# A change to a kernel

A Trainium2 kernel in raw Bass. Each change is traced through the code before it is run; then its result is given, and at the end why.

## The inputs

From the reference program:

~~~python
D_MODEL = 1024
BATCH = 1
SEQ = 512
DEPTH = 2
N_EVEN = (DEPTH + 1) // 2
N_ODD = DEPTH // 2
F32 = jnp.float32
NORM_EPS = 1e-6
D_FF = 2816
CONV_WIDTH = 4
LRU_WIDTH = D_MODEL // 2
LRU_BLOCKS = 8
LRU_BLOCK = LRU_WIDTH // LRU_BLOCKS
LRU_C = 8.0
RWKV_WIDTH = D_MODEL // 2
RWKV_HEADS = 8
RWKV_HEAD_DIM = RWKV_WIDTH // RWKV_HEADS
DECAY_RANK = 64
ICLR_RANK = 64
GATE_RANK = 128
RWKV_GN_EPS = 64e-5
SHIFT_WIDTH = 3 * RWKV_WIDTH + DECAY_RANK + ICLR_RANK + GATE_RANK
AB_IN = 2 * LRU_WIDTH + SHIFT_WIDTH
AB_MIX = LRU_WIDTH + RWKV_WIDTH
DN_HEADS = 8
DN_HEAD_DIM = 128
DN_WIDTH = DN_HEADS * DN_HEAD_DIM
DN_CHUNK = 64
C_IN = 4 * DN_WIDTH + 2 * DN_HEADS
kernel_name = 'hybrid_rglru_rwkv7_gdn_macaron'
~~~

The reference program's inputs, by name, type and shape:

~~~text
x: float32 [1, 512, 1024]
ffn_norm: float32 [2, 2, 1024]
ffn_w_gate: float32 [2, 2, 1024, 2816]
ffn_w_up: float32 [2, 2, 1024, 2816]
ffn_w_down: float32 [2, 2, 2816, 1024]
mix_norm: float32 [2, 1024]
final_norm: float32 [1024]
ab_w_in: float32 [1, 1024, 2816]
lru_conv_w: float32 [1, 4, 512]
lru_conv_b: float32 [1, 512]
lru_gate_a_w: float32 [1, 8, 64, 64]
lru_gate_a_b: float32 [1, 512]
lru_gate_x_w: float32 [1, 8, 64, 64]
lru_gate_x_b: float32 [1, 512]
lru_a_param: float32 [1, 512]
rwkv_mu: float32 [1, 1792]
rwkv_w0: float32 [1, 512]
rwkv_w2: float32 [1, 64, 512]
rwkv_a0: float32 [1, 512]
rwkv_a2: float32 [1, 64, 512]
rwkv_g2: float32 [1, 128, 512]
rwkv_k_k: float32 [1, 512]
rwkv_k_a: float32 [1, 512]
rwkv_r_k: float32 [1, 8, 64]
rwkv_ln_w: float32 [1, 512]
rwkv_ln_b: float32 [1, 512]
ab_w_out: float32 [1, 1024, 1024]
c_w_in: float32 [1, 1024, 4112]
dn_conv_w: float32 [1, 4, 3072]
dn_A_log: float32 [1, 8]
dn_dt_bias: float32 [1, 8]
dn_norm: float32 [1, 128]
c_w_out: float32 [1, 1024, 1024]
~~~

## The kernel

This version passes the check below. Parts that the changes do not touch are left out, as marked.

~~~python
from contextlib import ExitStack, contextmanager
import concourse.bass as bass
import numpy as np
from concourse import mybir
ALU = mybir.AluOpType
ACT = mybir.ActivationFunctionType
F32 = mybir.dt.float32
F32R = mybir.dt.float32r
P = 128
SEQ = 512
D_MODEL = 1024
D_FF = 2816
# ... lines 13 to 32 left out
for _name, _n in [
    ("ffn_norm", 4 * KB), ("mix_norm", 2 * KB), ("final_norm", KB),
    ("lru_conv_w", 16), ("lru_conv_b", 4), ("lru_gate_a_b", 4), ("lru_gate_x_b", 4), ("lru_a_param", 4),
    ("rwkv_mu", 14), ("rwkv_w0", 4), ("rwkv_a0", 4), ("rwkv_k_k", 4), ("rwkv_k_a", 4), ("rwkv_r_k", 4),
# ... lines 37 to 53 left out
class Steps:
    def __init__(self, eng, sem):
        self.eng, self.sem, self.base, self.n = eng, sem, 0, 0
    def inc(self, ins):
        ins.then_inc(self.sem, 1)
        self.n += 1
    def wait(self):
        self.eng.wait_ge(self.sem, self.base + self.n)
    def link(self, ins):
        self.inc(ins)
        self.wait()
# ... lines 65 to 69 left out
def layout(inputs):
# ... lines 71 to 76 left out
    packed = {
# ... lines 78 to 81 left out
        "rwkv_a0": cols(v["rwkv_a0"]), "rwkv_k_k": cols(v["rwkv_k_k"]), "rwkv_k_a": cols(v["rwkv_k_a"]),
# ... lines 83 to 106 left out
def hybrid_trunk_kernel(nc, x, params, const, w_gate, w_up, w_down, ab_in, ab_out, lru_a, lru_x,
# ... lines 108 to 132 left out
    with ExitStack() as ctx:
# ... lines 134 to 140 left out
        Q = 4 * SEQ
        X_AT = 0
        H_AT = X_AT + KB * SEQ
        ACT_AT = H_AT + 2 * KB * SEQ
# ... lines 145 to 170 left out
        def par(name, i=0):
            c = PARAMS[name][0] + i
            return PRM[:, c:c + 1]
# ... lines 174 to 199 left out
        XC, SIG = quad("XC", ACT_AT), quad("SIG", ACT_AT + Q)
        RG, IG = quad("RG", ACT_AT + 2 * Q), quad("IG", ACT_AT + 3 * Q)
        LA, LU = quad("LA", ACT_AT + 4 * Q), quad("LU", ACT_AT + 5 * Q)
        FACTORS = at("FACTORS", ACT_AT + 4 * Q, [P, 7, 4, SEQ])
        CUM, CPRE = quad("CUM", ACT_AT + 6 * Q), FACTORS[:, 0]
# ... lines 205 to 208 left out
        AL, KN, PINV = quad("AL", ACT_AT + 2 * Q), quad("KN", ACT_AT + 3 * Q), quad("PINV", ACT_AT + 5 * Q)
        T2, BV = quad("T2", ACT_AT + Q), quad("BV", ACT_AT + Q)
# ... lines 211 to 264 left out
        p_ready, low_ready, small_mm, low_read = sem("p_ready"), sem("low_ready"), sem("small_mm"), sem("low_read")
        cum_ready, exp_ready, kk_sq = sem("cum_ready"), sem("exp_ready"), sem("kk_sq")
# ... lines 267 to 352 left out
        after_ab = [
# ... lines 354 to 357 left out
            (ya_ready, 4), (ya_hi, 4), (ya_lo, 4), (z_kept, 14), (p_ready, 14), (low_ready, 2), (low_read, 8), (cum_ready, 2),
# ... lines 359 to 455 left out
        def _(pe):
# ... lines 457 to 572 left out
            def mix_out(phase, ready):
                n, c = norm_of[phase], base[phase] + AB_BLOCKS
                def rows_of(m, rows, wait):
                    more = (MORE_HI[:, m - 2], MORE_LO[:, m - 2]) if m in (2, 3) else None
                    unit(BANK[4 + m] if m < 4 else DOWN[m % 2], c + m, 0, (MIX_HI, MIX_LO), rows, rows[0] == 0, rows[-1] == KB - 1,
                         ready=ready if wait else None, at_col=rows[0], done=rows[-1] == KB - 1, weights=more)
# ... lines 579 to 590 left out
            for phase in plan:
# ... lines 592 to 609 left out
                if phase == "ab":
                    n, u0 = norm_of[phase], base[phase]
                    first_two(phase, (ab_bank(0), ab_bank(1)))
                    def aux_free(m):
                        if m in (4, 5):
                            pe.wait_ge(z_read, m - 1)
                        for name, first, count in ((gate_read, 0, 8), (low_read, 8, 8), (ss_max, 16, 4), (tr_read, 20, 4)):
# ... lines 617 to 623 left out
                    for t in range(2, AB_BLOCKS):
# ... lines 625 to 654 left out
                        if t == 20:
                            for b in range(4):
# ... lines 657 to 660 left out
                                pe.matmul(aux_bank(24 + b)[:, :], con("ones_half"), T2[:, b, :],
# ... lines 662 to 664 left out
                    def triangle_product(q, z):
# ... lines 666 to 673 left out
                        for r, a, c in four_ways:
                            cc = slice(c * CHUNK, (c + 1) * CHUNK)
                            mm = pe.matmul(head_block(4 * z + 2, a, c), AL[r, b, cc], CPRE[r, b, cc], start=True, stop=True)
# ... lines 677 to 684 left out
                    def back_product(q, z):
                        b = 2 * q + z
                        pe.wait_ge(mat_ready[z], 4 * q + 3)
                        for r, c in chunk_blocks():
                            cc = slice(c * CHUNK, (c + 1) * CHUNK)
                            mm = pe.matmul(BANK[4 * z + 2][r, cc], AL[r, b, cc], RF[r, b, cc], start=True, stop=True)
# ... lines 691 to 707 left out
                    for q in range(2):
# ... lines 709 to 717 left out
                        else:
# ... lines 719 to 722 left out
                            tokens_turned(4, AL, 0, upper=False, across=False)
# ... lines 724 to 772 left out
                    for c in range(NCHUNK):
# ... lines 774 to 781 left out
                        else:
                            pe.wait_ge(state_ready, c)
                            for b, r in heads_of:
                                mm = pe.matmul(scan_block(b, crossed(r) if b % 2 else r), CPRE[r, b, cc], SH[r, c, b, :], start=True, stop=True)
# ... lines 786 to 1086 left out
        def _(act):
# ... lines 1088 to 1176 left out
            for phase in plan:
# ... lines 1178 to 1227 left out
                if phase == "ab":
                    n, u0 = norm_of[phase], base[phase]
                    def sigmoids(k):
                        for b in range(4):
                            act.wait_ge(gate_mm, 4 * k + b + 1)
                            act.activation((RG, IG)[k][:, b, :], aux_bank(4 * k + b)[:, :], ACT.Sigmoid,
                                           bias=par(("lru_gate_a_b", "lru_gate_x_b")[k], b)).then_inc(gate_read, 1)
                    def decays(b):
                        for k in range(2):
                            m = 2 * b + k
                            act.wait_ge(small_mm, m + 1)
                            act.activation((SIG, AL)[k][:, b, :], aux_bank(8 + m)[:, :], ACT.Sigmoid,
                                           bias=par(("rwkv_w0", "rwkv_a0")[k], b)).then_inc(low_read, 1)
                    def conv_start(t):
                        act.wait_ge(z_read, t + 1)
                        act.activation(XC[:, t, :], PAD[:, t % 2, 3:3 + SEQ], ACT.Identity, scale=par("lru_conv_w", 12 + t),
                                       bias=par("lru_conv_b", t)).then_inc(conv_begun, 1)
                    for t in range(1, AB_BLOCKS):
# ... lines 1246 to 1264 left out
                        if t == 7:
# ... lines 1266 to 1269 left out
                            for b in range(4):
                                step.inc(act.activation(LA[:, b, :], RG[:, b, :], ACT.Exp, scale=LRU_NSCALE[:, b:b + 1]))
                            for b in range(4):
                                step.inc(act.activation(LU[:, b, :], RG[:, b, :], ACT.Tanh, scale=LRU_SCALE[:, b:b + 1]))
                        if t == 8:
# ... lines 1275 to 1277 left out
                            step.wait()
                            act.activation(CUM[:, :, :], LA[:, :, :], ACT.Square).then_inc(lru_sq, 1)
# ... lines 1280 to 1286 left out
                        if t == 10:
                            act.wait_ge(p_ready, 6)
                            for b in range(4):
                                act.activation(KKSQ[:, b, :], KF[:, b, :], ACT.Square, scale=par("rwkv_k_k", b)).then_inc(kk_sq, 1)
# ... lines 1291 to 1296 left out
                        if t == 14:
                            act.wait_ge(cum_ready, 1)
                            act.activation(PINV[:, :, :], CUM[:, :, :], ACT.Exp, scale=DECAY_C).then_inc(exp_ready, 1)
                        if t == 15:
                            act.wait_ge(exp_ready, 1)
                            act.wait_ge(cum_ready, 2)
                            act.activation(CUM[:, :, :], CUM[:, :, :], ACT.Exp, scale=-DECAY_C).then_inc(exp_ready, 1)
                            act.activation(CPRE[:, :, :], CPRE[:, :, :], ACT.Exp, scale=-DECAY_C).then_inc(exp_ready, 1)
# ... lines 1305 to 1326 left out
                if phase == "c":
# ... lines 1328 to 1331 left out
                    def piece():
                        g = next(pieces)
                        t, k = g // 4 - 1, g % 4
                        if k == 0 and 1 <= t < C_BLOCKS:
                            split_hi(u0 + t + 2, 0)
                        if k == 1 and 0 <= t < 24:
                            p, kind, s = t // 6, t % 6 // 2, t % 2
                            act.wait_ge(*c_z(t + 1))
                            if p >= 2:
                                act.wait_ge(*(c_qk_mm, c_out_mm, c_vtr_mm)[kind](2 * (p - 2) + s + 1))
                            act.activation(c_place(t)[:, :], PAD[:, t % 2, 3:3 + SEQ], ACT.Copy,
                                           scale=par("dn_conv_w", 72 + C_ORDER[t])).then_inc(c_tap.sem, 1)
                        u = t - 1
                        if k == 2 and 0 <= u < C_BLOCKS:
                            act.wait_ge(*(c_conv if u < 24 else c_z)(u + 1))
                            if u:
                                act.wait_ge(*c_silu(u))
                            act.activation(TANH[:, :], c_place(u)[:, :] if u < 24 else c_place(u), ACT.Tanh,
                                           scale=0.5).then_inc(c_tanh.sem, 1)
                        v = t - 2
                        if k == 3 and 24 <= v < 30:
                            if v == 24:
                                for s in range(2):
                                    act.wait_ge(*c_out_mm(4 + s + 1))
                            mixed_hi_copy(v - 24)
# ... lines 1357 to 1360 left out
                    def roots(p):
                        if p < 4:
                            act.wait_ge(*c_kn(p + 1))
                            step.inc(act.activation(LNK, KSS, ACT.Ln))
                        if p:
                            act.wait_ge(*c_ov(p))
                            step.inc(act.activation(RN, OV, ACT.Ln))
                        step.wait()
# ... lines 1369 to 1372 left out
                    def heads_back(p):
                        for s in range(2):
                            act.wait_ge(*c_ot_mm(2 * p + s + 1))
                            act.activation(O[:, 2 * p + s, :], banks(s)[2][:, :], ACT.Copy, scale=par("dn_norm")).then_inc(c_o.sem, 1)
# ... lines 1377 to 1535 left out
        def _(pool):
            def residual(n, i, j):
# ... lines 1538 to 1542 left out
                pool.tensor_tensor(ACC[:, :], ACC[:, :], US[:, j, :], ALU.add).then_inc(acc_ready[j], 1)
# ... lines 1544 to 1559 left out
            def triangle(q, z):
# ... lines 1561 to 1564 left out
                pool.tensor_tensor(w["TM"][:, :, :], w["TT"][:, :, :], half("ident"), ALU.subtract).then_inc(tm_ready[z], 1)
# ... lines 1566 to 1572 left out
            def branch_lo(b):
                pool.wait_ge(ya_hi, b + 1)
                pool.tensor_tensor(YA_LO[:, b, :], GG[:, b, :], YA_HI[:, b, :].bitcast(F32), ALU.subtract).then_inc(ya_lo, 1)
# ... lines 1576 to 1581 left out
            def stage(q, l):
# ... lines 1583 to 1588 left out
                pool.tensor_copy(STAGE[:, 0, :], (KF, AL)[q][:, l, :]).then_inc(staged, 1)
            step = Steps(pool, pool_step)
            clear(0)
            for phase in plan:
                if phase == "ab":
# ... lines 1594 to 1600 left out
                    fold(0, CPRE, 2)
# ... lines 1602 to 1611 left out
                    fold(1, CPRE, 2)
# ... lines 1613 to 1616 left out
                if phase == "c":
                    pool.wait_ge(unit_done, base[phase])
                    pool.memset(XTF_C[:, :, :], 0.0).then_inc(c_xtf_zero.sem, 1)
                    for p in range(HEADS // 2):
                        if p:
# ... lines 1622 to 1625 left out
                            pool.tensor_tensor(C_TM[:, :, :], C_TM[:, :, :], half("ident"), ALU.subtract).then_inc(c_tm.sem, 1)
# ... lines 1627 to 1651 left out
        def _(vec):
            def split_more(c, m, high, low):
                vec.wait_ge(hi_ready, c + m + 1)
                vec.tensor_tensor(low[:, m - 2, :], RAW[:, (c + m) % RING, 0:KB * P], high[:, m - 2, :].bitcast(F32),
                                  ALU.subtract).then_inc(lo_ready, 1)
            def split_lo(c, i):
                cols = units[c][1]
                vec.wait_ge(hi_ready, c + 4 * i + 1)
                vec.tensor_tensor(WS[:, 1, c % SPLIT, 0:cols], RAW[:, c % RING, 0:cols],
                                  WS[:, 0, c % SPLIT, 0:cols].bitcast(F32), ALU.subtract).then_inc(lo_ready, 1)
# ... lines 1662 to 1666 left out
            def residual_add(n, i, j, bank, factor, done):
                vec.wait_ge(unit_done, done)
                vec.scalar_tensor_tensor(X[:, 2 * i + j, :], bank[:, :], factor, X[:, 2 * i + j, :],
                                         ALU.mult, ALU.add).then_inc(x_ready[j], 1)
            def square_added(n, i, j):
# ... lines 1672 to 1676 left out
                vec.tensor_tensor(ACC[:, :], ACC[:, :], US[:, j, :], ALU.add).then_inc(acc_ready[j], 1)
            def residual_split(n, i, j, squares=False):
# ... lines 1679 to 1689 left out
                vec.tensor_tensor(H[:, 1, 2 * i + j, :], GS[:, j, :], H[:, 0, 2 * i + j, :].bitcast(F32),
                                  ALU.subtract).then_inc(h_ready[j], 1)
# ... lines 1692 to 1706 left out
            def product_lo(phase, i, j):
                q = ffn_index[phase] * (FB // 2) + i
                vec.wait_ge(ahi_ready[j], q + 1)
                vec.tensor_tensor(A[:, 1, 2 * i + j, :], US[:, j, :], A[:, 0, 2 * i + j, :].bitcast(F32),
                                  ALU.subtract).then_inc(act_ready[j], 1)
# ... lines 1712 to 1729 left out
            for i in range(KB // 2):
                for j in range(2):
                    w = norm_cols[0] + 2 * i + j
                    vec.wait_ge(hhi_ready[j], i + 1)
                    vec.scalar_tensor_tensor(H[:, 1, 2 * i + j, :], X[:, 2 * i + j, :], PRM[:, w:w + 1],
                                             H[:, 0, 2 * i + j, :].bitcast(F32), ALU.mult, ALU.subtract).then_inc(h_ready[j], 1)
# ... lines 1736 to 1746 left out
            for phase in plan:
                if base[phase]:
                    vec.wait_ge(sum_hi, norm_of[phase])
                    vec.tensor_tensor(SUM_LO[:, :], ACC[:, :], SUM_HI[:, :].bitcast(F32), ALU.subtract).then_inc(sum_lo, 1)
# ... lines 1751 to 1753 left out
                if phase.startswith("ffn"):
# ... lines 1755 to 1776 left out
                            up(i, j, base[phase])
                    for j in range(2):
                        up(FB // 2 - 1, j, base[phase] + 4 * (FB // 2 - 1))
                    with vec.Fori(0, KB // 2 - 1) as i:
                        for j in range(2):
                            down(i, j)
                    if phase == before_ab:
                        mu = PARAMS["rwkv_mu"][0]
                        step.inc(vec.tensor_scalar(KEEP[:, :], PRM[:, mu:mu + 14], -1.0, 1.0, ALU.mult, ALU.add))
                        S = [SMALL[:, k, :] for k in range(16)]
                        vec.wait_ge(sp_act, 1)
                        step.link(vec.tensor_scalar(S[2], S[1], 1.0, None, ALU.add))
                        vec.sem_inc(sp_vec, 1)
                        step.link(vec.tensor_scalar(S[4], S[2], 1.0, None, ALU.subtract))
                        step.link(vec.tensor_scalar(S[5], S[4], 0.0, None, ALU.is_equal))
                        step.link(vec.tensor_tensor(S[4], S[4], S[5], ALU.add))
                        step.link(vec.reciprocal(S[6], S[4]))
                        vec.wait_ge(sp_act, 2)
                        step.link(vec.tensor_tensor(S[7], S[3], S[5], ALU.add))
                        step.link(vec.tensor_tensor(S[7], S[7], S[1], ALU.mult))
                        step.link(vec.tensor_tensor(S[7], S[7], S[6], ALU.mult))
                        ap = PRM[:, PARAMS["lru_a_param"][0]:PARAMS["lru_a_param"][0] + 4]
                        step.link(vec.tensor_scalar(S[8], ap, -1.0, 0.0, ALU.mult, ALU.max))
                        step.link(vec.tensor_tensor(S[7], S[7], S[8], ALU.add))
                        step.link(vec.tensor_scalar(LRU_SCALE, S[7], 8.0, None, ALU.mult))
                        vec.tensor_scalar(LRU_NSCALE, S[7], -8.0, None, ALU.mult).then_inc(sp_vec, 1)
                    for j in range(2):
                        down(KB // 2 - 1, j)
                if phase == "ab":
                    n, u0 = norm_of[phase], base[phase]
                    vec.wait_ge(h_ready[1], KB // 2 * (n + 1))
                    vec.wait_ge(sum_ready, n + 1)
                    vec.memset(PAD[:, :, 0:3], 0.0).then_inc(pad_zero, 1)
                    vec.wait_ge(pad_zero, 1)
                    def z_block(t):
                        if t >= 20:
                            vec.wait_ge(silu_done, t - 19)
                        vec.wait_ge(unit_done, u0 + t + 1)
                        vec.tensor_tensor(PAD[:, t % 2, 3:3 + SEQ], ab_bank(t)[:, :], RSTD[:, :], ALU.mult).then_inc(z_read, 1)
                    def conv(t):
                        pad, dst = PAD[:, t % 2, :], XC[:, t, :]
                        vec.wait_ge(conv_begun, t + 1)
                        for k in (2, 1, 0):
                            ins = vec.scalar_tensor_tensor(dst, pad[:, k:k + SEQ], par("lru_conv_w", 4 * k + t), dst,
                                                           ALU.mult, ALU.add)
                            if k:
                                step.link(ins)
                        ins.then_inc(conv_ready, 1)
                        vec.wait_ge(conv_ready, t + 1)
                    def shift(t):
                        dst = ab_place(t)
                        vec.wait_ge(z_kept, t - 3)
                        vec.scalar_tensor_tensor(dst, PAD[:, t % 2, 2:2 + SEQ], par("rwkv_mu", ab_mix(t)), dst,
                                                 ALU.mult, ALU.add).then_inc(p_ready, 1)
                        vec.wait_ge(p_ready, t - 3)
                    def scan_branch(b):
                        step.link(vec.tensor_tensor_scan(XC[:, b, :], LA[:, b, :], IG[:, b, :], 0.0, ALU.mult, ALU.add))
                    def cumulate(b):
                        vec.wait_ge(low_read, 2 * b + 1)
                        step.inc(vec.tensor_tensor_scan(CUM[:, b, :], CST[:, NCONST - SEQ:NCONST], SIG[:, b, :], 0.0,
                                                        ALU.mult, ALU.add))
                    split_lo(u0 + 3, 0)
                    z_block(0)
                    z_block(1)
                    for t in range(4):
                        split_lo(u0 + t + 4, 0)
                        conv(t)
                        z_block(t + 2)
                    for t in (4, 5):
                        shift(t)
                    def bonus(b):
                        vec.wait_ge(bon_mm, b + 1)
                        vec.tensor_tensor(BV[:, b, :], aux_bank(24 + b)[:, :], VF[:, b, :], ALU.mult).then_inc(bv_ready, 1)
                    for t in range(6, AB_BLOCKS):
                        if t == AB_BLOCKS - 1:
                            for b in range(4):
                                bonus(b)
# ... lines 1854 to 1859 stand in the diff
                            vec.wait_ge(lru_sq, 1)
                            vec.scalar_tensor_tensor(flat(LU), flat(CUM), 1.0, flat(LU), ALU.add, ALU.mult).then_inc(lru_u2, 1)
                            vec.wait_ge(gate_read, 8)
                            step.link(vec.tensor_tensor(IG[:, :, :], IG[:, :, :], XC[:, :, :], ALU.mult))
                        if t == 10:
                            vec.wait_ge(lru_root, 1)
                            step.link(vec.tensor_tensor(IG[:, :, :], IG[:, :, :], LU[:, :, :], ALU.mult))
                            scan_branch(0)
                            scan_branch(1)
                        if t == 11:
                            scan_branch(2)
                            scan_branch(3)
                            cumulate(0)
                            cumulate(1)
                        if t == 12:
                            for b in range(4):
                                vec.wait_ge(norm_sum_mm, b + 1)
                                vec.tensor_scalar(KN[:, b, :], aux_bank(16 + b)[:, :], 1e-24, None, ALU.max).then_inc(ss_max, 1)
                        if t == 13:
                            cumulate(2)
# ... lines 1880 to 1887 stand in the diff
                                step.inc(vec.scalar_tensor_tensor(KN[:, b, :], KF[:, b, :], par("rwkv_k_k", b), KN[:, b, :],
                                                                  ALU.mult, ALU.mult))
                            step.wait()
                        if t == 16:
                            vec.wait_ge(cum_ready, 2)
                            for b in range(4):
                                vec.wait_ge(low_read, 2 * b + 2)
                                step.inc(vec.tensor_scalar(T2[:, b, :], AL[:, b, :], -1.0, par("rwkv_k_a", b), ALU.add, ALU.mult))
                            step.wait()
                            step.link(vec.tensor_tensor(AL[:, :, :], AL[:, :, :], KN[:, :, :], ALU.mult))
                        if t == 17:
                            vec.wait_ge(exp_ready, 3)
                            vec.tensor_tensor(CPRE[:, :, :], CPRE[:, :, :], KN[:, :, :], ALU.mult).then_inc(fm_ready, 1)
                        if t == 18:
                            step.link(vec.scalar_tensor_tensor(flat(KF), flat(T2), 1.0, flat(KF), ALU.add, ALU.mult))
                        if t == 19:
                            for b in range(4):
                                vec.scalar_tensor_tensor(T2[:, b, :], RF[:, b, :], par("rwkv_r_k", b), KF[:, b, :],
                                                         ALU.mult, ALU.mult).then_inc(bon_in, 1)
                            vec.tensor_tensor(AL[:, :, :], AL[:, :, :], PINV[:, :, :], ALU.mult).then_inc(fm_ready, 1)
                        if t == 20:
                            step.link(vec.tensor_copy(PEND[:, :, :], CUM[:, :, :].rearrange("p b (c k) -> p b c k", k=CHUNK)[:, :, :, CHUNK - 1]))
                            vec.wait_ge(bon_in, 4)
                            for src, factor in ((RF, CUM), (KF, PINV)):
                                vec.tensor_tensor(src[:, :, :], src[:, :, :], factor[:, :, :], ALU.mult).then_inc(fm_ready, 1)
                    def masked(q, z, k):
                        dst, mask = ((INV[z]["TT"], "strict"), (TKM[z], "strict"), (MKM[z], "upper"))[k]
                        vec.wait_ge(mat_mm[z], 3 * q + (k + 3) // 2)
                        if k and q:
                            vec.wait_ge(token_mm[z], q)
                        vec.tensor_tensor(by_head(dst), two_banks(4 * z + 2, upper=k == 2), mask_by_head(mask),
                                          ALU.mult).then_inc(mat_ready[z], 1)
                    def masked_back(q, z):
                        b = 2 * q + z
                        vec.wait_ge(mat_mm[z], 3 * q + 3)
                        vec.scalar_tensor_tensor(MBT[:, b, :].rearrange("p (t c) -> p t c", c=CHUNK),
                                                 BANK[4 * z + 2][:, :].rearrange("p (t c) -> p t c", c=CHUNK), -1.0,
                                                 half("upper"), ALU.mult, ALU.mult).then_inc(mat_ready[z], 1)
                    def first_turn(q, z):
                        vec.wait_ge(xt1_ready[z], q + 1)
                        turned(z, "XX", "XT").then_inc(x1_turned[z], 1)
                    masked(0, 0, 0)
                    masked(0, 1, 0)
                    vec.wait_ge(silu_done, 4)
                    for q in range(2):
                        if q == 0:
                            masked(q, 0, 1)
                        first_turn(q, 0)
                        if q:
                            masked(q, 0, 1)
                        masked(q, 0, 2)
                        level_masked(q, 0, 0)
                        first_turn(q, 1)
                        masked(q, 1, 1)
                        masked(q, 1, 2)
                        level_masked(q, 1, 0)
                        masked_back(q, 0)
                        level_masked(q, 0, 1)
                        masked_back(q, 1)
                        level_masked(q, 1, 1)
                        for l in range(2, 5):
                            level_masked(q, 0, l)
                            if l == 4 and q == 0:
                                masked(1, 0, 0)
                            level_masked(q, 1, l)
                        if q == 0:
                            masked(1, 1, 0)
                    for s in range(2):
                        vec.wait_ge(xx_read[s], 10)
                        vec.wait_ge(token_read[s], 4)
                    for c in range(NCHUNK):
                        if c:
                            g = GT[:, :, c * CHUNK:(c + 1) * CHUNK]
                            vec.wait_ge(predict_mm, c)
                            vec.tensor_tensor(by_pair(g), by_pair(g), scan_banks(), ALU.add).then_inc(predict_added, 1)
                        if c < NCHUNK - 1:
                            kept = BANK[2][:, 0:4 * CHUNK].rearrange("p (b v) -> p b v", v=CHUNK)
                            if c:
                                step.link(vec.tensor_tensor(SDEC[:, :, :], SH[:, c, :, :],
                                                            PEND[:, :, c - 1].unsqueeze(2).to_broadcast([P, 4, CHUNK]), ALU.mult))
                                vec.wait_ge(state_mm, 2 * c + 1)
                                vec.tensor_tensor(SDEC[:, :, :], SDEC[:, :, :], kept, ALU.add).then_inc(kept_read, 1)
                            else:
                                vec.wait_ge(state_mm, 1)
                                vec.tensor_copy(SDEC[:, :, :], kept).then_inc(kept_read, 1)
                            vec.wait_ge(kept_read, c + 1)
                            vec.wait_ge(state_mm, 2 * c + 2)
                            vec.tensor_tensor(SH[:, c + 1, :, :], SDEC[:, :, :],
                                              BANK[3][:, 0:4 * CHUNK].rearrange("p (b v) -> p b v", v=CHUNK),
                                              ALU.subtract).then_inc(state_ready, 1)
                            vec.wait_ge(state_ready, c + 1)
                    for b in range(4):
                        vec.wait_ge(out_mm, b + 1)
                        vec.tensor_tensor(YF[:, b, :], BANK[4 + b][:, :], YI[:, b, :], ALU.add).then_inc(out_read, 1)
                    for b in range(4):
                        vec.wait_ge(mean_mm, b + 1)
                        vec.wait_ge(out_read, b + 1)
                        vec.scalar_tensor_tensor(DF[:, b, :], BANK[b][:, :], -1.0 / CHUNK, YF[:, b, :],
                                                 ALU.mult, ALU.add).then_inc(dev_ready, 1)
# ... lines 1987 to 1990 left out
                    def mixed_rest(b):
                        vec.wait_ge(mixed_hi, b + 1)
                        vec.tensor_tensor(YB_LO[:, b, :], YF[:, b, :], YB_HI[:, b, :].bitcast(F32),
                                          ALU.subtract).then_inc(mixed_lo, 1)
                    vec.wait_ge(decay_ready, 1)
                    for b in range(4):
                        step.link(vec.tensor_tensor(DF[:, b, :], DF[:, b, :], TMPQ[:, b, :], ALU.mult))
                        step.link(vec.scalar_tensor_tensor(DF[:, b, :], DF[:, b, :], par("rwkv_ln_w", b), BV[:, b, :], ALU.mult, ALU.add))
                        vec.wait_ge(g_mm, b + 1)
                        vec.scalar_tensor_tensor(YF[:, b, :], DF[:, b, :], par("rwkv_ln_b", b), BANK[b][:, :],
                                                 ALU.add, ALU.mult).then_inc(mixed_ready, 1)
# ... lines 2002 to 2007 left out
                if phase == "c":
# ... lines 2009 to 2014 left out
                    vec.tensor_tensor(CTS[:, 1, :, :], CT[:, :, :], CTS[:, 0, :, :].bitcast(F32), ALU.subtract).then_inc(c_tail_lo.sem, 1)
                    def tail():
                        vec.wait_ge(*c_tail_mm(2))
                        for k in range(2):
                            step.inc(vec.tensor_copy(TL[:, 10 + k], BANK[7][:, 0:64].rearrange("p (t k h) -> p t k h", t=TT, k=2)[:, :, k, :]))
                        step.wait()
                        vec.sem_inc(tail_scaled.sem, 1)
                        db = PARAMS["dn_dt_bias"][0]
                        vec.tensor_tensor(TL[:, 4], TL[:, 11], PRM[:, db:db + HEADS].unsqueeze(1).to_broadcast([P, TT, HEADS]),
                                          ALU.add).then_inc(tail_scaled.sem, 1)
                        vec.wait_ge(*al_act(1))
                        step.link(vec.tensor_scalar(TL[:, 7], TL[:, 6], 1.0, None, ALU.add))
                        vec.sem_inc(al_vec.sem, 1)
                        step.link(vec.tensor_scalar(TL[:, 12], TL[:, 7], 1.0, None, ALU.subtract))
                        step.link(vec.tensor_scalar(TL[:, 13], TL[:, 12], 0.0, None, ALU.is_equal))
                        step.link(vec.tensor_tensor(TL[:, 12], TL[:, 12], TL[:, 13], ALU.add))
                        step.link(vec.reciprocal(TL[:, 14], TL[:, 12]))
                        vec.wait_ge(*al_act(3))
                        step.link(vec.tensor_tensor(TL[:, 15], TL[:, 8], TL[:, 13], ALU.add))
# ... lines 2034 to 2037 left out
                        step.link(vec.tensor_tensor(TL[:, 15], TL[:, 15], TL[:, 16], ALU.add))
# ... lines 2039 to 2046 left out
                    def mixed_rest(h):
                        vec.wait_ge(*c_hi(h + 1))
                        vec.tensor_tensor(C_LO[:, h, :], O[:, h, :], C_HI[:, h, :].bitcast(F32), ALU.subtract).then_inc(c_lo.sem, 1)
                    def piece():
                        g = next(pieces)
                        t, k = g // 4 - 1, g % 4
                        pad = PAD[:, t % 2, :]
                        dst = KQV[t // 6 % 2][t % 6 // 2][t % 2] if 0 <= t < 24 else None
                        if k == 0 and 0 <= t < C_BLOCKS:
                            vec.wait_ge(unit_done, u0 + t + 1)
                            vec.tensor_tensor(pad[:, 3:3 + SEQ] if t < 24 else GATE_C[:, t % 4, :], c_bank(t)[:, :], RSTD[:, :],
                                              ALU.mult).then_inc(c_z.sem, 1)
                        if k == 0 and 0 <= t - 27 < 6:
                            mixed_rest(t - 27)
                        if k == 1 and 1 <= t < C_BLOCKS:
                            split_lo(u0 + t + 2, 0)
                        if k == 2 and dst is not None:
                            vec.wait_ge(*c_z(t + 1))
                            vec.wait_ge(*c_tap(t + 1))
                            for r in (2, 1):
                                step.wait()
                                step.inc(vec.scalar_tensor_tensor(dst[:, :], pad[:, r:r + SEQ], par("dn_conv_w", 24 * r + C_ORDER[t]),
                                                                  dst[:, :], ALU.mult, ALU.add))
                        if k == 2 and 0 <= t - 26 < 6:
                            gate(t - 26)
                        if k == 3 and dst is not None:
                            step.wait()
                            vec.scalar_tensor_tensor(dst[:, :], pad[:, 0:SEQ], par("dn_conv_w", C_ORDER[t]), dst[:, :],
                                                     ALU.mult, ALU.add).then_inc(c_conv.sem, 1)
                        u = t - 1
                        if k == 3 and 0 <= u < C_BLOCKS:
                            x_ = KQV[u // 6 % 2][u % 6 // 2][u % 2][:, :] if u < 24 else GATE_C[:, u % 4, :]
                            vec.wait_ge(*c_tanh(u + 1))
                            vec.scalar_tensor_tensor(x_, TANH[:, :], 1.0, x_, ALU.add, ALU.mult).then_inc(c_silu.sem, 1)
                    def banks(s):
                        return BANK[2 + 3 * s:5 + 3 * s]
                    def key_norms(p):
                        if p:
                            vec.wait_ge(*c_sqk(p))
                        vec.wait_ge(*c_ksq(2 * p + 2))
                        step.link(vec.tensor_scalar(KSS, KEY_SUMS, 4 * EPS, None, ALU.add))
                        step.link(vec.reciprocal(BR2[p % 2], KSS))
                        vec.wait_ge(*beta_ready(1))
                        vec.tensor_tensor(BR2[p % 2], BR2[p % 2], BETA[:, :, 2 * p:2 * p + 2].rearrange("p t s -> p s t"),
                                          ALU.mult).then_inc(c_kn.sem, 1)
                    def query_norms(p):
                        vec.wait_ge(*c_qsq(2 * p + 2))
                        vec.tensor_scalar(QN[p % 2], QUERY_SUMS, 4 * EPS, P * EPS, ALU.add, ALU.mult).then_inc(c_qn.sem, 1)
                    def out_sums(p):
                        for s in range(2):
                            vec.wait_ge(*c_osq(2 * p + s + 1))
                        if p:
                            vec.wait_ge(*c_rn(p))
                        vec.wait_ge(*c_qn(p + 1))
                        vec.scalar_tensor_tensor(OV, OSS, 1.0 / P, QN[p % 2], ALU.mult, ALU.add).then_inc(c_ov.sem, 1)
                    def heads_scaled(p):
                        vec.wait_ge(*c_rn(p + 1))
                        for s in range(2):
                            vec.tensor_tensor(CS[s]["OTOK"][:, :, :], quarters(banks(s)[0][:, :]), token_cols(RN[:, s, :]),
                                              ALU.mult).then_inc(c_otok.sem, 1)
                    def turn_crossed():
                        same, other = slice(0, HALF_BANK), slice(HALF_BANK, SEQ)
                        vec.transpose(flat(C_XT)[:, same], flat(C_XX)[:, same])
                        for r in (slice(0, CHUNK), slice(CHUNK, P)):
                            ins = vec.transpose(flat(C_XT)[crossed(r), other], flat(C_XX)[r, other])
                        ins.then_inc(c_xt.sem, 1)
                    def turn(dst, src):
                        return vec.transpose(flat(dst), flat(src))
                    def decay_differences(p):
                        for s in range(2):
                            h = 2 * p + s
                            vec.wait_ge(*c_row_mm(2 * p + s + 1))
                            if p:
                                vec.wait_ge(*c_att(2 * (p - 1) + s + 1))
                            for j in range(TT):
                                ins = vec.scalar_tensor_tensor(CS[s]["DT"][:, j, :], banks(s)[2][:, j * P:(j + 1) * P],
                                                               GSUM[:, j, h:h + 1], con("future"), ALU.subtract, ALU.min)
                            ins.then_inc(c_dd.sem, 1)
                    def core(p):
                        K, QQ, V = KQV[p % 2]
                        cols = [slice(j * P, (j + 1) * P) for j in range(TT)]
                        if p:
                            out_sums(p - 1)
                        piece()
                        vec.wait_ge(*c_kn(p + 1))
                        for s in range(2):
                            b0, b1, b2 = banks(s)
                            vec.wait_ge(*c_dexp(2 * p + s + 1))
                            vec.wait_ge(*c_kk_mm(2 * p + s + 1))
                            for j, c in enumerate(cols):
                                ins = vec.scalar_tensor_tensor(CS[s]["TT"][:, j, :], b1[:, c], BR2[p % 2][:, s, j:j + 1],
                                                               CS[s]["DT"][:, j, :], ALU.mult, ALU.mult)
                            ins.then_inc(c_tt.sem, 1)
                        piece()
                        if p:
                            piece()
                        else:
                            vec.wait_ge(*c_tth(4))
                            vec.tensor_tensor(C_TM[:, :, :], C_TTH[:, :, :], half("strict"), ALU.mult).then_inc(c_tm.sem, 1)
                            vec.wait_ge(*c_tm(1))
                            vec.tensor_tensor(C_TM[:, :, :], C_TM[:, :, :], half("ident"), ALU.subtract).then_inc(c_tm.sem, 1)
                        vec.wait_ge(*c_tm(2 * p + 2))
# ... lines 2149 to 2155 stand in the diff
                        def query_decays():
                            for s in range(2):
                                vec.wait_ge(*c_qk_mm(2 * p + s + 1))
                                if p:
                                    vec.wait_ge(*c_ot_mm(2 * p - 1 + s))
                                vec.tensor_tensor(CS[s]["ATT"][:, :, :], quarters(banks(s)[2][:, :]), CS[s]["DT"][:, :, :],
                                                  ALU.mult).then_inc(c_att.sem, 1)
                        def query_scaled(s):
                            vec.wait_ge(*c_erow(2 * p + s + 1))
                            vec.wait_ge(*c_qsq(2 * p + s + 1))
                            vec.tensor_tensor(QQ[s][:, :], QQ[s][:, :], O[:, 2 * p + s, :], ALU.mult).then_inc(c_qe.sem, 1)
                        u_bank = banks(0)[1]
                        for l in range(5):
# ... lines 2169 to 2176 stand in the diff
                                query_decays()
                            piece()
                            if l in (3, 4):
                                query_scaled(l - 3)
                            piece()
                            if l < 4:
                                vec.wait_ge(*c_xx(5 * p + l + 1))
                                turn_crossed()
                        if p < 3:
                            decay_differences(p + 1)
                        piece()
                        piece()
                        piece()
                        piece()
                        for s in range(2):
                            b0, b1, b2 = banks(s)
                            h = 2 * p + s
                            vec.wait_ge(*c_mt_mm(2 * p + s + 1))
                            for k in range(2):
                                ins = vec.scalar_tensor_tensor(CS[s]["MT"][:, k, :], con("ident"), CD[:, k + 1, h:h + 1], b2[:, cols[k]],
                                                               ALU.mult, ALU.subtract)
                            ins.then_inc(c_mt.sem, 1)
                            vec.wait_ge(*c_qw_mm(2 * p + s + 1))
                            vec.wait_ge(*c_qe(2 * p + s + 1))
                            vec.tensor_tensor(QQ[s][:, P:SEQ], QQ[s][:, P:SEQ], b1[:, 0:3 * P], ALU.subtract).then_inc(c_qw.sem, 1)
                        piece()
                        for k in range(2):
                            for s in range(2):
                                b0, b1, b2 = banks(s)
                                vec.wait_ge(*c_n(2 * p + s + 1))
                                vec.wait_ge(*c_scan_mm(4 * p + 2 * k + s + 1))
                                vec.tensor_tensor(CS[s]["NS"][:, k + 1, :], CS[s]["NS"][:, k + 1, :], b2[:, cols[2 + k]],
                                                  ALU.add).then_inc(c_state.sem, 1)
                            piece()
                        if p < 3:
                            key_norms(p + 1)
                        piece()
                    for g in range(32):
                        piece()
                        if g == 11:
                            vec.wait_ge(*c_tail_mm(1))
                            vec.tensor_tensor(TF[0:2 * HEADS, :], BANK[5][0:2 * HEADS, :], RSTD[0:2 * HEADS, :],
                                              ALU.mult).then_inc(tf_ready.sem, 1)
                        if g == 18:
                            tail()
                        if g == 29:
                            vec.wait_ge(*gcum_mm(1))
                            vec.tensor_copy(GSUM, BANK[7][:, 128:160].rearrange("p (t h) -> p t h", t=TT)).then_inc(gtok_ready.sem, 1)
                            vec.tensor_copy(TL[:, 19], BANK[7][:, 192:224].rearrange("p (t h) -> p t h", t=TT)).then_inc(gtok_ready.sem, 1)
                            vec.wait_ge(*gtok_ready(2))
                            vec.tensor_tensor(TL[:, 18], TL[:, 19], GSUM, ALU.subtract).then_inc(gtok_ready.sem, 1)
                    decay_differences(0)
                    key_norms(0)
                    vec.wait_ge(*c_decays(1))
                    for p in range(HEADS // 2):
                        core(p)
                    piece()
                    out_sums(3)
                    for g in range(3):
                        piece()
                    heads_scaled(3)
                    piece()
                    split_more(u0 + C_BLOCKS, 2, MORE_C_HI, MORE_C_LO)
                    for g in range(3):
                        piece()
                    split_more(u0 + C_BLOCKS, 3, MORE_C_HI, MORE_C_LO)
                    for h in (6, 7):
                        gate(h)
                    for h in (6, 7):
                        mixed_rest(h)
                    vec.wait_ge(*c_lo(HEADS))
                    vec.sem_inc(mixer_done[phase], 1)
                if phase in ("ab", "c"):
                    c0 = base[phase] + (AB_BLOCKS if phase == "ab" else C_BLOCKS)
                    vec.wait_ge(acc_clear, norm_of[phase] + 2)
                    for m in range(KB):
                        bank = BANK[(0, 1, 3, 6)[m]] if phase == "c" and m < 4 else BANK[4 + m] if phase == "ab" and m < 4 else DOWN[m % 2]
# ... lines 2254 to 2267 left out
            vec.tensor_tensor(LAST_SUM, LAST_ROOT, BANK[7][:, 0:TT], ALU.add).then_inc(sums_added, 1)
# ... lines 2269 to 2289 left out
~~~

## The check

Each version is built for the chip and then run in the instruction-level simulator with its race detector on. The run must end, and the outputs must be finite and agree with the reference within bounds. A version can fail by a data race, a semaphore race, a deadlock, NaN or inf, wrong values, a read of memory that it has not written, or a refusal by the build. The simulator fills memory that was never written with NaN and refuses most reads of bytes that still belong to an earlier tile.

## Change 1, to the kernel above

~~~diff
--- before.py
+++ after.py
@@ -1854,6 +1854,8 @@
                         z_block(t)
                         if t < AB_BLOCKS - 2:
                             split_lo(u0 + t + 2, 0)
+                        if t == 14:
+                            vec.tensor_tensor(CPRE[:, :, :], CUM[:, :, :], SIG[:, :, :], ALU.subtract).then_inc(cum_ready, 1)
                         if t < 18:
                             shift(t)
                         if t == 9:
@@ -1880,8 +1882,6 @@
                             cumulate(3)
                             step.wait()
                             vec.sem_inc(cum_ready, 1)
-                        if t == 14:
-                            vec.tensor_tensor(CPRE[:, :, :], CUM[:, :, :], SIG[:, :, :], ALU.subtract).then_inc(cum_ready, 1)
                         if t == 15:
                             vec.wait_ge(inv_norm_ready, 1)
                             for b in range(4):
@@ -2149,7 +2149,8 @@
                         vec.tensor_tensor(C_XT[:, :, :], C_TM[:, :, :], half("minus1"), ALU.mult).then_inc(c_xt1.sem, 1)
                         vec.wait_ge(*c_xt1(p + 1))
                         turn(C_XX, C_XT).then_inc(c_x1.sem, 1)
-                        piece()
+                        for k in range(1 if p else 2):
+                            piece()
                         if p:
                             heads_scaled(p - 1)
                         query_norms(p)
@@ -2169,8 +2170,8 @@
                             vec.wait_ge(*c_u_mm(5 * p + l + 1))
                             if l == 0:
                                 vec.tensor_tensor(C_IU[:, :, :], halves(u_bank[:, :]), half("minus2"), ALU.mult).then_inc(c_iu.sem, 1)
-                                for k in range(2 if p else 3):
-                                    piece()
+                                piece()
+                                piece()
                             else:
                                 vec.tensor_tensor(by_head(C_IU), two_banks(2), minus_by_head(2 << l), ALU.mult).then_inc(c_iu.sem, 1)
                             if l == 1:
~~~

### Trace

1. The hunks in order.
 - Hunks 1 and 2 (`ab`): the Vector op `CPRE = CUM - SIG`, which raises `cum_ready`, moves from after `shift(14)` to before it, after `z_block(14)` and `split_lo(u0 + 16, 0)`.
 - Hunk 3 (`c`, `core`): the single `piece()` after `c_x1` becomes two for p=0 and stays one for p>0.
 - Hunk 4: at l=0 the pieces after `c_iu` become two for every p (p=0 had three).

2. CPRE inputs. At t=13 `cumulate(3)` is followed by `step.wait()` and `vec.sem_inc(cum_ready, 1)`, so all CUM scans have completed. Does SIG still have a pending writer? `cumulate(b)` waits `low_read` 2b+1, and for b=3 that is 7. ScalarE raises SIG's part of block b as increment 2b+1, so all four SIG blocks have landed.

3. CPRE destination. CPRE is `FACTORS[:, 0]` at ACT_AT+4Q, LA's bytes. LA's printed readers are the Square that raises `lru_sq` (waited at t=9) and the scans at t=10 and 11. Each scan is linked, so Vector has waited for its completion. LU sits at +5Q, and PINV is written there by ScalarE at t=14; CPRE does not reach it. PINV's exponential only reads CUM, so two reads of CUM overlap harmlessly.

4. Did `shift(14)` give CPRE a needed wait? It waits `z_kept` 11 and later `p_ready` 11. Its destination is `ab_place(14)`, whose definition is left out; it is the projected block, already in use in either order. The waits moved behind CPRE concern PAD and that block, not LA, CUM or SIG as far as the printed lines show. `z_block(16)` reuses PAD slot 0 and still comes after `shift(14)` with its `p_ready` wait.

5. Can `cum_ready` be met by a different increment? The first is the `sem_inc` after `step.wait()` at t=13; the second is on the moved operation, issued later in Vector's stream. ScalarE waits 1 for PINV and 2 before overwriting CUM and CPRE; Vector waits 2 at t=16 before T2 overwrites SIG's bytes. Values and order are unchanged. Signalling earlier adds no cycle, since the moved operation itself has no wait.

6. Piece numbering for p=0. The loop before `core` consumes g=0..31. Core(0) takes 32 and 33, then formerly 34 after `c_x1` and 35, 36, 37 after `c_iu`. Now it takes 34, 35, then 36, 37. The sequence is kept, and the total stays 24 per core: 2+2+2+10+4+1+2+1. For p=1 the start is 56 and pieces 56..59 precede `c_iu`; for p=3 they are 104..107.

7. What does g=35 do? t=7, k=3: `step.wait()`, then the last tap into `KQV[1][0][1]`, raising `c_conv` to 8. Then u=6 waits `c_tanh` 7 and updates `KQV[1][0][0]`, raising `c_silu` to 7. Both buffers are of pair 1, while core(0) uses `KQV[0]`. The two earlier taps are step increments from g=34, covered by `step.wait()`. PAD slot 1 is rewritten only at g=40, so this read keeps its distance.

8. Is there a cycle? Vector now withholds `c_qn` 1 and `c_iu` 1 until `c_tanh` 7. ScalarE produces that in its g=34 piece, needing `c_conv` 7 and `c_silu` 6, both produced by Vector at g=31. Thus g=34 itself needs nothing from the delayed operations. The open question is whether ScalarE, before its g=34, waits for a product of `c_iu` 1. Its core schedule is left out. Vector's g=34 already needs `c_tap` 8 from ScalarE's g=33 before `c_iu`.

9. A comparison for p=1: g=59 is k=3 at t=13 and waits `c_tanh` 13, from ScalarE's g=58, the third piece of the core. It stands before `c_iu` 6. After the change p=0 has the same placement, its fourth piece before `c_iu`, relying on the third on ScalarE. A cycle would need ScalarE's p=0 order to differ; no printed line shows that.

10. The delayed work. `query_norms(0)` writes `QN[0]`, read by `out_sums(0)` in core(1), after `c_qn` 1. `C_IU` is still written after `c_u_mm` 1, and `c_x1` was raised before the moved piece, so TensorE can proceed to that product. No count target changes.

11. Weighing: the CPRE move is closed by `step.wait()` at t=13 and the linked LA scans. The riskiest access is the earlier g=35 wait on `c_tanh` 7; its inputs are available from g=31, and the p>0 placement matches, with the unseen ScalarE order as the residual risk. The forecast is that the version passes.

Verdict before the run: it passes the check (chance of passing: 86 in 100).

### Result

The version passed the check.

## Why change 1 passed

A near version read memory that it had not written, or went out of bounds:

~~~text
RuntimeError: Attempt to read data for sbuf tensor SIG_63 (id: 20) accessed memory that's potentially conflicting with
  - T2_78 (line 140, 
~~~

From that version to this one:

~~~diff
--- before.py
+++ after.py
@@ -1855,4 +1855,6 @@
                         if t < AB_BLOCKS - 2:
                             split_lo(u0 + t + 2, 0)
+                        if t == 14:
+                            vec.tensor_tensor(CPRE[:, :, :], CUM[:, :, :], SIG[:, :, :], ALU.subtract).then_inc(cum_ready, 1)
                         if t < 18:
                             shift(t)
@@ -1881,10 +1883,4 @@
                             step.wait()
                             vec.sem_inc(cum_ready, 1)
-                            for b in range(4):
-                                vec.wait_ge(low_read, 2 * b + 2)
-                                step.inc(vec.tensor_scalar(T2[:, b, :], AL[:, b, :], -1.0, par("rwkv_k_a", b), ALU.add, ALU.mult))
-                            step.wait()
-                        if t == 14:
-                            vec.tensor_tensor(CPRE[:, :, :], CUM[:, :, :], SIG[:, :, :], ALU.subtract).then_inc(cum_ready, 1)
                         if t == 15:
                             vec.wait_ge(inv_norm_ready, 1)
@@ -1895,4 +1891,8 @@
                         if t == 16:
                             vec.wait_ge(cum_ready, 2)
+                            for b in range(4):
+                                vec.wait_ge(low_read, 2 * b + 2)
+                                step.inc(vec.tensor_scalar(T2[:, b, :], AL[:, b, :], -1.0, par("rwkv_k_a", b), ALU.add, ALU.mult))
+                            step.wait()
                             step.link(vec.tensor_tensor(AL[:, :, :], AL[:, :, :], KN[:, :, :], ALU.mult))
                         if t == 17:
~~~

The weak point is SIG's lifetime. `CPRE = CUM - SIG` is its last printed reader, and T2 occupies the same bytes: `SIG` and `T2` are both placed at `ACT_AT + Q`. The change moves that reader from after `shift(14)` to before it. It stays after the last `cumulate`'s `step.wait()` at t=13, and before `vec.wait_ge(cum_ready, 2)` at t=16, which precedes the T2 writes. The second `cum_ready` increment is the subtract's own completion, so T2 cannot land first.

In the near version the four T2 writes stood at t=13, right after `vec.sem_inc(cum_ready, 1)`, and the subtract followed at t=14. SIG was then already replaced. The message names a read of `SIG_63` conflicting with `T2_78`; the reader is likely the subtract, as the text is cut off. Putting T2 behind the wait at t=16 cures it; the subtract's place around `shift(14)` does not matter, since both places come after t=13.

The `c` edit keeps the piece sequence: core(0) still takes g=34 to 37 by the end of the l=0 pair, and only g=35 moves ahead of `query_norms` and `c_iu`.

The rule is the check's own: most reads of bytes now holding another tile are refused. The addresses come from the code.

On a chip. No chip run of this version is shown, and a pass in the simulator leaves that open.

The trace in hindsight. The forecast was right. Step 5 decided it, with its wait for 2 "before T2 overwrites SIG's bytes"; step 2 closed the scans. Recounted: 2+2+2+10+4+1+2+1 = 24 pieces, p=1 starts at 56 and p=3 at 104, g=35 is t=7, k=3, and `c_tanh` 7 needs `c_conv` 7 and `c_silu` 6, both raised at g=31. Step 4 rested on the left-out `ab_place`, and steps 8, 9 and 11 on ScalarE's left-out core order. The pass settles in the simulator that this order makes no cycle. The final weighing named the g=35 wait as riskiest and gave the SIG/T2 overlap less weight than the near run shows it deserves.

To carry over. When an operation is moved among hand-placed buffers that share an address, find the last reader of the old name and the first writer of the new one, and check that a wait on that reader's completion stands between them.
